# A change to a kernel

A Trainium2 kernel in raw Bass. Each change is traced through the code before it is run; then its result is given, and at the end why.

## The inputs

From the reference program:

~~~python
D_MODEL = 1024
BATCH = 1
SEQ = 256
DEPTH = 1
NSA_WIDTH = D_MODEL // 2
POOL_WIDTH = D_MODEL // 4
SGU_WIDTH = D_MODEL // 4
MIX_WIDTH = NSA_WIDTH + POOL_WIDTH + SGU_WIDTH
NSA_HEADS = 8
NSA_KV_GROUPS = 2
HEADS_PER_GROUP = NSA_HEADS // NSA_KV_GROUPS
HEAD_DIM = NSA_WIDTH // NSA_HEADS
KV_WIDTH = NSA_KV_GROUPS * HEAD_DIM
GATE_WIDTH = NSA_HEADS * 3
CMP_STRIDE = 16
CMP_LEN = 2 * CMP_STRIDE
CMP_HIDDEN = 2 * HEAD_DIM
SEL_BLOCK = 64
SEL_TOPK = 16
N_LOCAL_SEL = 2
SEL_RATIO = SEL_BLOCK // CMP_STRIDE
SEL_AGG = (1.0, 2.0, 2.0, 2.0, 1.0)
FORCE_SCORE = 1e9
WINDOW = 512
Q_BLOCK = 128
REL_BUCKETS = 32
REL_MAX_DIST = 1024
POOL_WINDOWS = (2, 4, 8, 16)
POOL_GROUPS = len(POOL_WINDOWS)
POOL_CH = POOL_WIDTH // POOL_GROUPS
SGU_GROUPS = 4
SGU_CH = SGU_WIDTH // SGU_GROUPS
SGU_CHUNK = 128
IN_WIDTHS = (NSA_WIDTH, KV_WIDTH, KV_WIDTH, KV_WIDTH, KV_WIDTH, KV_WIDTH, KV_WIDTH,
             GATE_WIDTH, POOL_WIDTH, SGU_WIDTH, SGU_WIDTH)
MEM_LEN = 256
def setup_inputs(seed=0):
    out = dict(first_inputs(seed))
    for name, value in second_inputs(seed + 1).items():
        if name != "x":
            out[name + "_2"] = value
    return out
def setup_inputs(seed=0):
    import zlib
    import numpy as np
    out = dict(_drawn_inputs(seed))
    spreads = {}
    factors = {'cmp_b1': 8.0,
     'cmp_b2': 8.0,
     'sgu_norm_b': 8.0,
     'conv_b': 6.794,
     'norm_mix_2': 5.807,
     'gdn_norm_2': 8.0,
     'dsa_q_norm_2': 8.0,
     'dsa_k_norm_2': 8.0,
     'conv_dw_b_2': 8.0,
     'conv_ln_g_2': 64.0,
     'conv_ln_b_2': 43.938,
     'norm_mem_2': 8.0,
     'norm_cross_2': 8.0,
     'xa_q_norm_2': 8.0,
     'xa_k_norm_2': 8.0,
     'norm_mlp_2': 15.185}
    for name, (base, spread) in spreads.items():
        noise = np.random.default_rng([zlib.crc32(name.encode()), seed]).standard_normal(out[name].shape)
        drawn = base * np.exp(spread * noise) if base else spread * noise
        out[name] = __import__('jax').numpy.asarray(drawn.astype(out[name].dtype))
    for name, factor in factors.items():
        out[name] = (out[name] * factor).astype(out[name].dtype)
    return out
~~~

## The kernel

This version passes the check below. Parts that the changes do not touch are left out, as marked.

~~~python
from contextlib import ExitStack
import numpy as np
import concourse.bass as bass
from concourse import mybir
F32 = mybir.dt.float32
F32R = mybir.dt.float32r
ALU = mybir.AluOpType
ACT = mybir.ActivationFunctionType
AX = mybir.AxisListType.X
P = 128
SEQ = 256
TT = SEQ // P
D = 1024
KD = D // P
EPS = 1e-6
MASKED = -1e30
LARGEST = 3.4e38
HEADS = 8
GROUPS = 2
HG = HEADS // GROUPS
HEAD_ORDER = tuple(g * HG + i for i in range(HG) for g in range(GROUPS))
DK = 64
CMP_STRIDE = 16
CMP_LEN = 32
NCMP = SEQ // CMP_STRIDE - 1
# ... lines 26 to 29 left out
POOL_WINDOWS = (2, 4, 8, 16)
REL_BUCKETS = 32
# ... lines 32 to 37 stand in the diff
DSA_HEADS = 4
DSA_TOPK = 64
# ... lines 40 to 44 left out
def t5_bucket(dist):
# ... lines 46 to 48 left out
    scale = np.float32(np.log(REL_MAX_DIST / exact))
# ... lines 50 to 52 left out
    at, out = 0, {}
# ... lines 54 to 57 left out
PAR, NPAR = columns([
# ... lines 59 to 61 left out
    ("conv_w", FFN_PAIRS * 6), ("conv_b", FFN_PAIRS * 2), ("gdn_conv", 48), ("a_log", 1), ("dt_bias", 1),
    ("gdn_norm", 1), ("w_qb", 512), ("w_qi", 512), ("w_kvb", 128), ("dq_norm", 1), ("dk_norm", 1),
    ("conv_dw", 2 * CONV_TAPS), ("dw_b", 2), ("ln_g", 2), ("ln_b", 2), ("xq_norm", 1), ("xk_norm", 1),
# ... lines 65 to 73 stand in the diff
EPS_VALUES = [EPS, 64 * EPS, P * EPS, 0, 0, 0, 0, 0]
GAIN = {n: i for i, n in enumerate(["mix", "memkv", "mem", "ffn", "mix2", "mem2", "cross", "mlp"])}
def shape_constants():
    c = np.zeros((P, NCON), np.float32)
    def put(name, a):
        lo, hi = CON[name]
        c[:a.shape[0], lo:hi] = a.reshape(a.shape[0], hi - lo)
    i = np.arange(P)
    row, col = i[:, None], i[None, :]
    same = row // CHUNK == col // CHUNK
    r64, c64 = row % CHUNK, np.arange(CHUNK)[None, :]
    put("ident", np.eye(P))
    put("neg_half", np.full((P, 8), -0.5))
# ... lines 87 to 103 stand in the diff
    counts = np.zeros((P, 2, SEQ), np.float32)
# ... lines 105 to 112 stand in the diff
    h = np.zeros((REL_BUCKETS + 1, DIST_COLS), np.float32)
    h[np.where(dist < 0, REL_BUCKETS, t5_bucket(dist)), np.arange(DIST_COLS)] = 1
# ... lines 115 to 136 left out
NORMED = [(n, t, half) for n in ("mix", "memkv", "mem", "mem2", "ffn", "mix2", "cross", "mlp") for t in range(TT)
# ... lines 138 to 140 left out
def plan():
    tiles = []
# ... lines 143 to 150 left out
    tiles.extend((n,) for n in ("q0", "q1", "bias_row", "kcvc", "kskw", "vsvw", "gates_parts", "pool", "gates", "u"))
# ... lines 152 to 155 left out
        tiles.extend(("cmp_s", t, g) for g in range(GROUPS))
# ... lines 157 to 172 left out
    tiles.extend((n,) for n in ("ug0", "ug1", "cq", "ck", "ab_parts", "dq", "dqi", "dk", "abw", "ab"))
# ... lines 174 to 183 left out
    tiles.extend((n, t) for n in ("gu", "gw") for t in range(TT))
# ... lines 185 to 193 left out
            tiles.extend(("row_all", "xk", i) for i in range(2))
# ... lines 195 to 214 left out
    for j in range(MLP_UNITS + MLP_LAG):
        if j < MLP_UNITS:
            units.append(("m1", j))
        if j >= MLP_LAG:
            units.append(("m2", j - MLP_LAG))
    fills = [("s", t, h) for t in range(TT) for h in HEAD_ORDER]
    pairs = ("o", "xq_sums", "ga", "row_d", "kA", "vA")
    for product in ("mv", "o", "out", "wo", "down", "il", "ga", "row_l", "row_d", "ln_mean", "kA", "dl", "vA", "dpT", "out2",
                    "xq_sums", "xwo", "m2"):
        fills += [(product, i) for i in range(1 if product == "ln_mean" else 2 if product in pairs else 4)]
    return tiles, units, fills
def block_kernel(nc, a, out):
    ctx = ExitStack()
    with ctx:
# ... lines 229 to 234 left out
        with nc.sbuf_tensor("x_normed", [P, TT, D], F32) as xn:
# ... lines 236 to 239 left out
        par = sb("par", [P, NPAR])
# ... lines 241 to 246 left out
        with nc.sbuf_tensor("arena", [P, ARENA], F32) as arena:
# ... lines 248 to 254 left out
        def parc(name):
            return par[:, PAR[name][0]:PAR[name][1]]
        def conc(name):
            return con[:, CON[name][0]:CON[name][1]]
        def cut(at, *shape):
            n = int(np.prod(shape))
            assert at + n <= ARENA
            v = arena[:, at:at + n]
            if len(shape) == 1:
                return v
            names = "abcd"[:len(shape)]
            return v.rearrange(f"p ({' '.join(names)}) -> p {' '.join(names)}", **dict(zip(names, shape)))
# ... lines 267 to 272 left out
        def eps_col(v):
            k = CON["eps"][0] + EPS_VALUES.index(v)
            return con[:, k:k + 1]
        ident = conc("ident")
        gains = parc("gains").rearrange("p (s k) -> p s k", k=KD)
        tiles, units, fills = plan()
# ... lines 279 to 281 left out
        tile_full = sem("tile_full")
        tile_read = [sem(f"tile_read{b}") for b in range(NB)]
        acc_full = sem("acc_full")
        acc_read = sem("acc_read")
        unit_loaded = [sem(f"unit_loaded{s}") for s in range(RING)]
        unit_spent = sem("unit_spent")
        def bank(name):
            return banks[TILE[name] % NB]
        def full(name):
            return tile_full, TILE[name] + 1
        def drained(name):
            return tile_read[TILE[name] % NB], TILE[name] // NB + 1
        def reader(name):
            return tile_read[TILE[name] % NB]
        def acc(name):
            return accs[FILL[name] % 4]
        def acc_filled(name):
            return acc_full, FILL[name] + 1
        def acc_drained(name):
            return acc_read, FILL[name] + 1
# ... lines 302 to 353 left out
        rstd_ready = sem("rstd_ready")
# ... lines 355 to 357 left out
        normed = sem("x_normed_ready")
# ... lines 359 to 401 left out
        softplus_ln = sem("softplus_ln_ready")
        decay_sum = sem("decay_summed")
        decay_exp = sem("decay_exps_ready")
        rows_ready = sem("gate_rows_ready")
# ... lines 406 to 422 left out
        qT = cut(0, 4, SEQ)
        toeplitz = cut(1024, HEADS, SEQ)
        pairs = cut(3072, 2, GROUPS, SEQ)
# ... lines 426 to 505 left out
        dsq = cut(2432, 2, SEQ)
        dsk = cut(2944, SEQ)
        w_idx = cut(3968, TT, 4)
        gate_parts = cut(15872, SEQ)
        ab_parts = cut(11840, SEQ)
# ... lines 511 to 524 left out
        gate_rows = cut(15424, 4, SEQ)
        row_tmp = cut(17472, 2, SEQ)
        gate_cols = cut(18496, TT, 4, GDN_HEADS)
# ... lines 528 to 533 stand in the diff
        xv = post_gain[:, :].rearrange("p (s n) -> p s n", s=TT)
        bke, kdec, bv, u_n, wT = [[cut(1024 * i + 512 * t, GDN_HEADS, P) for t in range(TT)] for i in range(5, 10)]
        pair_of = [cut(512 * t, GDN_HEADS, 2, CHUNK) for t in range(TT)]
        qkT = [cut(3200 + 256 * t, GDN_HEADS, CHUNK) for t in range(TT)]
        invT = [cut(2048 + 512 * t, GDN_HEADS, P) for t in range(TT)]
        gamma = [cut(9728 + 256 * t, GDN_HEADS, CHUNK) for t in range(TT)]
        step_s = [[cut(8192 + 512 * n + 256 * t, GDN_HEADS, CHUNK) for t in range(TT)] for n in range(2)]
        l2_sq = xn[:, :, :].rearrange("p t d -> p (t d)").rearrange("p (h t) -> p h t", h=8)
        oT = cut(2048, GDN_HEADS, SEQ)
        o_sq = cut(0, GDN_HEADS, SEQ)
# ... lines 544 to 551 left out
        low_half = [cut(2048 + 512 * i, 2, SEQ) for i in range(2)]
        relu2_s = [cut_split(16448 + 1024 * i, 2, 2, SEQ) for i in range(3)]
# ... lines 554 to 560 stand in the diff
            squared.remove(((post, 1), 0))
            squared.insert(squared.index(((stage, 0), 0)), ((post, 1), 0))
        SQUARED = {n: i + 1 for i, n in enumerate(squared)}
# ... lines 564 to 567 left out
        def stat(name, j=0):
            c = 2 * STATI[name] + j
            return stats[:, c:c + 1]
# ... lines 571 to 601 left out
        def cols(w, lo, n):
            return w[:, :, lo:lo + n]
        def rows(w, i, n=2):
            return w.rearrange("(k p) c -> p k c", p=P)[:, n * i:n * i + n, :]
        def source(u):
# ... lines 607 to 617 left out
            kind, i = u
# ... lines 619 to 673 left out
            def link(ins):
                chain[0] += 1
                ins.then_inc(pool_chain, 1)
                pool.wait_ge(pool_chain, chain[0])
# ... lines 678 to 760 left out
                pool.tensor_copy(pair_of[t][:, :, 1, :], conc("block_eye").unsqueeze(1).broadcast_to([P, GDN_HEADS, CHUNK])
                                 ).then_inc(first_eye, 1)
# ... lines 763 to 792 left out
        def _(act):
            chain = [0]
            def link(ins):
                chain[0] += 1
                ins.then_inc(act_chain, 1)
                act.wait_ge(act_chain, chain[0])
# ... lines 799 to 806 left out
            def drain(name, dst, src, func=ACT.Copy, **kw):
                act.wait_ge(*full(name))
                return act.activation(dst, src, func, **kw)
# ... lines 810 to 841 left out
            act.dma_start(xn[:, :, :], a["mem"].rearrange("(t p) d -> p t d", p=P)).then_inc(mem_in, 16)
            act.wait_ge(*drained(("kcvc",)))
            for g in range(GROUPS):
                src = kcvcT[DK * g:DK * g + DK]
                act.dma_start(pairs[0:DK, :, g, :], src).then_inc(shifted_in, 16)
                act.dma_start(pairs[DK:P, :, g, 0:SEQ - 1], src[:, :, 1:SEQ]).then_inc(shifted_in, 16)
            high_parts(upto("pool"))
            drain(("kskw",), keysT, halves(("kskw",))).then_inc(reader(("kskw",)), 1)
            high_parts(upto("u"))
            drain(("vsvw",), values.rearrange("p j t d -> p t j d"),
                  bank(("vsvw",))[:, :].rearrange("p (t j d) -> p t j d", t=TT, j=2)).then_inc(reader(("vsvw",)), 1)
            drain(("gates_parts",), gate_parts, bank(("gates_parts",))[:, 0:SEQ]).then_inc(reader(("gates_parts",)), 1)
            high_parts(upto("v"))
            drain(("gates",), gates.rearrange("p t h b -> p t (h b)"),
                  bank(("gates",))[:, 0:48].rearrange("p (t n) -> p t n", t=TT), ACT.Sigmoid).then_inc(reader(("gates",)), 1)
            act.wait_ge(mem_in, 16)
# ... lines 858 to 866 stand in the diff
                  ).then_inc(reader(("cmp_parts",)), 1)
            high_rows("memkv")
# ... lines 869 to 874 left out
            drain(("v",), v_g, halves(("v",)), ACT.Gelu_apprx_tanh).then_inc(reader(("v",)), 1)
            high_parts(upto(("mk", 1)))
            def head_exps(t, first, end):
                for n in range(first, end):
                    h = HEAD_ORDER[n]
                    act.wait_ge(first_max, HEADS * t + n + 1)
                    act.wait_ge(*acc_drained(("s", t, h)))
                    for j in range(2):
                        ins = act.activation(probs[t][h][:, j, :], probs[t][h][:, j, :], ACT.Exp, scale=-1.0,
                                             bias=soft[:, t, 0, h, j + 1:j + 2], accum_out=soft[:, t, 1, h, j + 1:j + 2])
# ... lines 885 to 960 left out
            for hp in range(2):
# ... lines 962 to 964 left out
                for t in range(TT):
                    act.wait_ge(neg_max, TT + 2 * hp + t + 1)
                    for j in range(2):
                        h = 2 * hp + j
                        ins = act.activation(mprobs[t][:, h, :], bank(("ms", t, hp))[:, SEQ * j:SEQ * j + SEQ], ACT.Exp,
                                             bias=msoft[:, t, 0, h:h + 1], accum_out=msoft[:, t, 1, h:h + 1])
# ... lines 971 to 993 left out
            def last_tap(j):
                if j >= 3:
                    act.wait_ge(gated, j - 2)
                for g in range(2):
                    act.wait_ge(*drained(("up_half", j, g)))
                    ins = act.activation(conv[j % 3][:, g, :], up_sum[j % 2][:, g, :], ACT.Identity,
                                         scale=cw[:, j, g, 2:3], bias=cb[:, j, g:g + 1])
# ... lines 1001 to 1034 left out
            drain(("ug1",), gate_s, halves(("ug1",)), ACT.Sigmoid).then_inc(reader(("ug1",)), 1)
            high_parts(upto("ck"))
            drain(("cq",), cqT, halves(("cq",))).then_inc(reader(("cq",)), 1)
            high_parts(upto(("qkv", 0)))
            drain(("ck",), ckvT, bank(("ck",))[:, 0:SEQ])
            act.activation(kidxT, bank(("ck",))[:, SEQ:512], ACT.Copy).then_inc(reader(("ck",)), 1)
            high_parts(upto(("qkv", 1)))
            drain(("ab_parts",), ab_parts, bank(("ab_parts",))[:, 0:SEQ]).then_inc(reader(("ab_parts",)), 1)
            drain(("dq",), dqT, halves(("dq",))).then_inc(reader(("dq",)), 1)
            drain(("dqi",), dqiT, halves(("dqi",))).then_inc(reader(("dqi",)), 1)
            drain(("dk",), dkT, bank(("dk",))[:, 0:SEQ])
            act.activation(dv, bank(("dk",))[:, SEQ:SEQ + P].rearrange("p (t d) -> p t d", t=TT), ACT.Copy
# ... lines 1047 to 1061 stand in the diff
            for i in range(2):
                act.wait_ge(*drained(("xk", i)))
                act.activation(xk_sq[:, 2 * i:2 * i + 2, :], xkT[:, 2 * i:2 * i + 2, :], ACT.Square)
            gconv = parc("gdn_conv").rearrange("p (c w) -> p c w", w=4)
            def gdn_last_tap(i):
                name = ("qkv", i)
                act.wait_ge(*full(name))
                for c in range(2):
                    ins = act.activation(qkv[:, 2 * i + c, :], bank(name)[:, SEQ * c:SEQ * c + SEQ], ACT.Copy,
                                         scale=gconv[:, 2 * i + c, 3:4])
# ... lines 1072 to 1077 left out
            for t in range(TT):
                for par in range(2):
                    f = ("il", 2 * t + par)
                    n = P * (t + 1)
                    act.wait_ge(*acc_filled(f))
# ... lines 1083 to 1094 stand in the diff
                high_parts(upto(("qkv", i)) + 2)
                if i == 5:
# ... lines 1097 to 1099 left out
                if i == 1:
                    for n in range(2):
                        drain(("dr", n), exp_decay[:, 2 * n:2 * n + 2, :], halves(("dr", n)), ACT.Exp
                              ).then_inc(reader(("dr", n)), 1)
                    for t in range(TT):
                        f = ("ga", t)
                        act.wait_ge(*acc_filled(f))
                        act.activation(gamma[t], acc(f)[:, 0:SEQ].rearrange("p (h i) -> p h i", h=GDN_HEADS),
                                       ACT.Exp).then_inc(acc_read, 1)
                gdn_silu(i - 1)
                if i == 4:
                    act.wait_ge(silu_done, 4)
                    for c in range(0, 8, 2):
                        ins = act.activation(l2_sq[:, c:c + 2, :], qkv[:, c:c + 2, :], ACT.Square)
                    ins.then_inc(row_squares, 1)
            gdn_silu(5)
            drain(("z", 0), zT[:, 0:2, :], halves(("z", 0)), ACT.Silu).then_inc(reader(("z", 0)), 1)
            drain(("z", 1), zT[:, 2:4, :], halves(("z", 1)), ACT.Silu).then_inc(reader(("z", 1)), 1)
            high_parts(upto(("out2", MIX_ORDER[0])))
            act.wait_ge(*acc_drained(("ln_mean", 0)))
            act.activation(conv_sq, conv_y, ACT.Square).then_inc(conv_sq_ready, 1)
            name = ("ln_var",)
            drain(name, conv_sq[:, 0, :], bank(name)[:, 0:SEQ], ACT.Sqrt, scale=1.0 / SEQ, bias=eps_col(EPS)
# ... lines 1123 to 1130 left out
            def sparse_exps(t):
                for par in range(2):
                    act.wait_ge(d_max, 2 * t + par + 1)
                    act.wait_ge(*acc_drained(("dl", 2 * t + par)))
                    for j in range(2):
                        h = 2 * j + par
                        ins = act.activation(dprobs[t][:, h, :], dprobs[t][:, h, :], ACT.Exp, scale=-1.0,
                                             bias=dsoft[:, t, 0, h:h + 1],
# ... lines 1139 to 1164 left out
            for c in range(2):
                ins = act.activation(mixT[:, 6 + c, :], conv_y[:, c, :], ACT.Silu, scale=parc("ln_g")[:, c:c + 1],
                                     bias=parc("ln_b")[:, c:c + 1])
# ... lines 1168 to 1243 left out
        def _(dve):
            chain = [0]
            def link(ins):
                chain[0] += 1
                ins.then_inc(dve_chain, 1)
                dve.wait_ge(dve_chain, chain[0])
# ... lines 1250 to 1259 left out
            def summed(name):
                dve.wait_ge(squares, SQUARED[name, 1])
                dve.scalar_tensor_tensor(out=stat(name), in0=stat(name), scalar=D * EPS, in1=stat(name, 1), op0=ALU.add,
                                         op1=ALU.add).then_inc(sums_ready, 1)
# ... lines 1264 to 1335 left out
            def score_heads(t, first, end):
                n = P * (t + 1)
                for h in HEAD_ORDER[first:end]:
# ... lines 1339 to 1346 left out
                    ins.then_inc(acc_read, 1)
            def compressed_scores(t):
                for g in range(GROUPS):
# ... lines 1350 to 1352 left out
                    dve.tensor_tensor(cmp_p[:, t, hs, 0:NCMP],
                                      bank(name)[:, 0:HG * NCMP].rearrange("p (h c) -> p h c", h=HG),
                                      cmp_bias[:, t, hs, :], ALU.add).then_inc(reader(name), 1)
                dve.wait_ge(*drained(("cmp_s", t, 0)))
                dve.wait_ge(*drained(("cmp_s", t, 1)))
                link(dve.tensor_reduce(soft[:, t, 0, :, 0], cmp_p[:, t, :, 0:NCMP], AX, ALU.max))
                link(dve.tensor_scalar(soft[:, t, 0, :, 0], soft[:, t, 0, :, 0], MASKED / 2, -1.0, ALU.max, ALU.mult))
                dve.tensor_tensor(cmp_p[:, t, :, 0:NCMP], cmp_p[:, t, :, 0:NCMP],
                                  soft[:, t, 0, :, 0:1].broadcast_to([P, HEADS, NCMP]), ALU.add).then_inc(neg_max, 1)
# ... lines 1362 to 1367 stand in the diff
                    low_rows("memkv", t, half)
            low_parts(upto(("mk", 0)))
            score_heads(1, 0, 4)
            for t in range(TT):
                dve.wait_ge(*drained(("v",)))
                link(dve.bn_stats(v_moments[:, t, :], v_g[:, t, :]))
                dve.bn_aggr(stats[:, 2 * STATI[("sgu", t)]:2 * STATI[("sgu", t)] + 2], v_moments[:, t, :]).then_inc(sgu_stat, 1)
# ... lines 1375 to 1575 left out
            def conv_taps(first, end):
                y = conv_y[:, 0, :]
                for w in range(first, min(end, CONV_TAPS)):
                    src = y_pad[:, 0, w:w + SEQ]
# ... lines 1580 to 1596 left out
            def gdn_taps(i):
                name = ("qkv", i)
                dve.wait_ge(tap3, i + 1)
                for s in (1, 2, 3):
                    for c in range(2):
                        o = qkv[:, 2 * i + c, s:SEQ]
                        ins = dve.scalar_tensor_tensor(out=o, in0=bank(name)[:, SEQ * c:SEQ * c + SEQ - s],
                                                       scalar=gconv[:, 2 * i + c, 3 - s:4 - s], in1=o, op0=ALU.mult,
                                                       op1=ALU.add)
# ... lines 1606 to 1625 stand in the diff
            dve.tensor_copy(gate_cols, bank(("cols",))[:, 0:32].rearrange("p (t k h) -> p t k h", t=TT, k=4)
                            ).then_inc(reader(("cols",)), 1)
            low_parts(upto(("qkv", 3)))
            dve.wait_ge(*drained(("abw",)))
            for t in range(TT):
                for par in range(2):
                    dve.wait_ge(*acc_drained(("il", 2 * t + par)))
# ... lines 1633 to 1653 left out
            def row_inverse(tag):
                roots = ROOTS[tag][2]
# ... lines 1656 to 1691 left out
            dve.wait_ge(*acc_filled(f))
# ... lines 1693 to 1695 left out
            ins.then_inc(acc_read, 1)
# ... lines 1697 to 1703 left out
                return bank(name)[:, 0:SEQ].rearrange("p (h i) -> p h i", h=GDN_HEADS)
            for kind in ("kk", "qk"):
                for t in range(TT):
                    name = (kind, t)
                    dve.wait_ge(*full(name))
                    dve.wait_ge(*acc_drained(("ga", t)))
                    dve.tensor_tensor(pair_of[t][:, :, 0, :] if kind == "kk" else qkT[t], blocks_of(name), gamma[t], ALU.mult
                                      ).then_inc(reader(name), 1)
            topk_rounds(1, 2)
            def keys_by_token(t):
                f = ("kA", t)
                dve.wait_ge(*drained(("cols",)))
                dve.wait_ge(*acc_filled(f))
                dve.tensor_tensor(bke[t], acc_heads(f), col(t, 1), ALU.mult)
                dve.tensor_tensor(kdec[t], acc_heads(f), col(t, 2), ALU.mult).then_inc(acc_read, 1)
            def values_by_token(t):
                f = ("vA", t)
                dve.wait_ge(*acc_filled(f))
                dve.tensor_tensor(bv[t], acc_heads(f), col(t, 0), ALU.mult).then_inc(acc_read, 1)
            def conv_scaled():
                dve.wait_ge(*drained(("ln_var",)))
                link(dve.reciprocal(conv_sq[:, 0, :], conv_sq[:, 0, :]))
                dve.tensor_tensor(conv_y, conv_y, conv_sq[:, 0:1, :].broadcast_to([P, 2, SEQ]), ALU.mult).then_inc(conv_norm, 1)
# ... lines 1727 to 1759 left out
            signs = conc("signs").rearrange("p (l i) -> p l i", l=LEVELS)
# ... lines 1761 to 1852 left out
            scale_tile("cross", 0)
            turned_tile("cross", 0)
# ... lines 1855 to 1857 left out
            scale_tile("cross", 1)
            turned_tile("cross", 1)
# ... lines 1860 to 1863 left out
                dve.tensor_scalar(xq_root[:, hp], acc(("xq_sums", hp))[:, 0:4].rearrange("p (t j) -> p t j", t=TT),
                                  P * EPS, None, ALU.add).then_inc(acc_read, 1)
# ... lines 1866 to 1945 left out
        def _(pe):
            def open_tile(name):
                i = TILE[name]
                if i >= NB:
                    pe.wait_ge(tile_read[i % NB], i // NB)
                return banks[i % NB]
# ... lines 1952 to 1974 left out
            def summed(lo, n):
                return conc("sum_parts")[:, lo:lo + n]
# ... lines 1977 to 2157 left out
            def head_rows(h):
                return slice(DK * (h // HG), DK * (h // HG) + DK)
# ... lines 2160 to 2186 left out
            def compress_out():
# ... lines 2188 to 2193 left out
                for j in range(4):
                    for g in range(GROUPS):
                        ins = pe.matmul(ps[32 * j:32 * j + NCMP, 64 + DK * g:64 + DK * g + DK],
                                        cmp_hT[:, 1, NCMP * g:NCMP * g + NCMP], w2[:, 1, :], start=True, stop=True)
# ... lines 2198 to 2209 stand in the diff
                        score_pair(0, i)
            def within_v(step):
# ... lines 2212 to 2427 left out
            ins.then_inc(tile_full, 1)
# ... lines 2429 to 2439 stand in the diff
                pe.wait_ge(acc_read, FILL[f] - 3)
                return acc(f)
            pe.wait_ge(*drained(("dqi",)))
            for t in range(TT):
                for par in range(2):
# ... lines 2445 to 2450 left out
                    ins.then_inc(acc_full, 1)
            split_pair(("qkv", 1), "mix2")
            def pick_row(p, n=P):
# ... lines 2454 to 2488 stand in the diff
            def sum_rows(ps, row, group, squared, start=False, stop=False):
                return pe.matmul(ps[32 * group:32 * group + 32, 0:SEQ], row, squared, start=start, stop=stop)
            def row_col(i):
# ... lines 2492 to 2522 stand in the diff
            ps = open_acc(("ln_mean", 0))
            for c in range(2):
                ins = pe.matmul(ps[:, 0:SEQ], conc("ones"), conv_y[:, c, :], start=(c == 0), stop=(c == 1))
            ins.then_inc(acc_full, 1)
            qT2, kT2, vT2 = qkv[:, 0:4, :], qkv[:, 4:8, :], qkv[:, 8:12, :]
            pe.wait_ge(*acc_drained(("row_l", 3)))
# ... lines 2529 to 2552 left out
            def sparse_probs(t):
                pe.wait_ge(d_weighed, t + 1)
                for par in range(2):
# ... lines 2556 to 2560 left out
                    ins.then_inc(acc_full, 1)
            def sparse_mixed():
                ps = open_tile(("do",))
                pe.wait_ge(*acc_drained(("dpT", 3)))
# ... lines 2565 to 2570 left out
            def four(name, lhs, rhs):
                ps = open_tile(name)
# ... lines 2573 to 2578 stand in the diff
            key_products("qk", qT2)
            by_token("kA", kT2)
# ... lines 2581 to 2643 left out
            for n in range(NCHUNK):
# ... lines 2645 to 2667 left out
                if n:
                    for h in range(GDN_HEADS):
                        pe.matmul(ps[:, CHUNK * h:CHUNK * h + CHUNK], state[(n - 1) % 2][:, h, :],
                                  qeT[:, h, CHUNK * n:CHUNK * n + CHUNK], start=(h == 0), stop=False)
                for h in range(GDN_HEADS):
                    ins = pe.matmul(ps[:, CHUNK * h:CHUNK * h + CHUNK], v_new[r, h, :], qkT[t][r, h, :],
# ... lines 2674 to 2698 stand in the diff
                             lambda n, p, kk, t: act_s["out2"][p][:, 2 * pair[n] + kk, P * t:P * t + P],
                             lambda n: low_there(("mix", "out2", pair[n])), lambda: rows_T("cross", 0))
# ... lines 2701 to 2706 left out
                    ins = token_tile_of_pair(ps, "cross", ("xq", 0), t, c)
# ... lines 2708 to 2821 left out
    both = {}
# ... lines 2823 to 2885 left out
~~~

## The check

Each version is built for the chip and then run in the instruction-level simulator with its race detector on. The run must end, and the outputs must be finite and agree with the reference within bounds. A version can fail by a data race, a semaphore race, a deadlock, NaN or inf, wrong values, a read of memory that it has not written, or a refusal by the build. The simulator fills memory that was never written with NaN and refuses most reads of bytes that still belong to an earlier tile.

## Change 1, to the kernel above

~~~diff
--- before.py
+++ after.py
@@ -32,6 +32,7 @@
 REL_MAX_DIST = 1024
 DIST_COLS = 2 * SEQ
 GDN_HEADS = 4
+GATES = 64
 CHUNK = 64
 NCHUNK = SEQ // CHUNK
 LEVELS = 6
@@ -65,9 +66,9 @@
 ])
 CON, NCON = columns([
     ("ident", 128), ("neg_half", 8), ("eps", 8), ("root_scale", 1), ("root_bias", 1), ("pick_col", 64),
-    ("signs", LEVELS * CHUNK), ("block_eye", CHUNK), ("later", CHUNK), ("neg_pick", 4), ("half_col", 32), ("block_ones", 128),
+    ("signs", LEVELS * CHUNK), ("block_eye", CHUNK), ("later", CHUNK), ("neg_pick", 4), ("half_col", 34), ("block_ones", 128),
     ("ones", 128), ("inv_count", 512), ("chunk_keep", SEQ),
-    ("sum_parts", 32),
+    ("sum_parts", 40),
 ])
 CON_FIRST = CON["root_bias"][1]
 PAR_FIRST = PAR["gains"][1]
@@ -87,17 +88,19 @@
     put("eps", np.tile(np.array(EPS_VALUES, np.float32), (P, 1)))
     c[:, CON["pick_col"][0] + 32] = 1
     kind, group = i % 32, i // 32
-    sparse = (kind == 3) | (kind == 4)
-    put("root_scale", np.where(kind == 0, P, np.where(kind == 2, 1 / P, np.where(sparse & (group == 2), 1 / 64, 1)))[:, None])
-    put("root_bias", np.where(kind == 0, P * EPS, np.where(sparse & (group < 2), 64 * EPS, EPS))[:, None])
-    put("half_col", (np.arange(32)[None, :] == 3 + row // 64).astype(np.float32))
+    queries = (kind < 2) & (group < 2)
+    cross = ((kind == 2) | (kind == 7)) & (group % 2 == 1)
+    sparse = (kind > 2) & (kind < 7)
+    put("root_scale", np.where(queries, P, np.where(cross, 1 / P, np.where(sparse & (group == 2), 1 / 64, 1)))[:, None])
+    put("root_bias", np.where(queries, P * EPS, np.where(sparse & (group == 0), 64 * EPS, EPS))[:, None])
+    put("half_col", (np.arange(34)[None, :] == 5 + row // 64).astype(np.float32))
     put("signs", np.stack([
         (r64 == c64).astype(np.float32)
         - ((r64 // (2 * n) == c64 // (2 * n)) & (r64 % (2 * n) >= n) & (c64 % (2 * n) < n))
         for n in (2 ** level for level in range(LEVELS))], 1))
     put("block_eye", (r64 == c64).astype(np.float32))
     put("later", np.where(c64 >= r64, 0, MASKED))
-    put("neg_pick", -(row == np.arange(4)[None, :]).astype(np.float32))
+    put("neg_pick", -(row % 32 == np.arange(4)[None, :]).astype(np.float32))
     put("block_ones", same.astype(np.float32))
     put("ones", np.ones((P, P)))
     t = np.arange(SEQ)
@@ -105,8 +108,8 @@
     for g, w in enumerate(POOL_WINDOWS):
         counts[64 * (g % 2):64 * (g % 2) + 64, g // 2] = np.float32(1) / np.minimum(t + 1, w).astype(np.float32)
     put("inv_count", counts)
-    put("chunk_keep", np.tile((t % CHUNK != 0).astype(np.float32), (4, 1)))
-    put("sum_parts", np.tile(np.eye(32), (4, 1)))
+    put("chunk_keep", np.tile((t % CHUNK != 0).astype(np.float32), (GATES, 1)))
+    put("sum_parts", np.tile(np.eye(32), (4, 2))[:, 0:40])
     return c
 def bucket_one_hots():
     dist = np.arange(DIST_COLS) - (SEQ - 1)
@@ -528,6 +531,8 @@
         state = [cut(at, GDN_HEADS, P) for at in (18528, 512)]
         v_new = cut(19040, GDN_HEADS, P)
         a_rate = cut(19552, 1)
+        gate_par = cut(19554, 2)
+        head_params = par[0:4, PAR["a_log"][0]:PAR["dt_bias"][1]]
         kbT = cut(20480, GDN_HEADS, SEQ)
         qeT = cut(21504, GDN_HEADS, SEQ)
         exp_decay = hT[:, 0:GDN_HEADS, :]
@@ -554,7 +559,7 @@
         xk_sq = mixT[:, 0:4, :]
         root_rows = cut(17984, 2, SEQ)
         ROOTS = {"all": (conc("root_scale"), conc("root_bias"), root_rows[:, 0, :]),
-                 "o": (1.0 / P, eps_col(EPS), root_rows[:, 1, :])}
+                 "o": (1.0 / P, eps_col(EPS)[0:64], root_rows[0:64, 1, :])}
         STATI = {n: i for i, n in enumerate(STATS)}
         squared = [(n, j) for n in STATS if n[0] != "sgu" for j in range(2 if n in SUMMED else 1)]
         for post, stage in BY_TILE[:3]:
@@ -858,9 +863,8 @@
             for t in range(TT):
                 square(("memkv", t), xn[:, t, :])
             drain(("pool",), pool_a[:, :, 16:272], halves(("pool",))).then_inc(reader(("pool",)), 1)
-            for t in range(TT):
-                act.wait_ge(rstd_ready, STATI[("memkv", t)] + 1)
-                act.activation(xn[:, t, :], xn[:, t, :], ACT.Copy, scale=stat(("memkv", t))).then_inc(normed, 1)
+            act.wait_ge(rstd_ready, STATI[("memkv", 0)] + 1)
+            act.activation(xn[:, 0, :], xn[:, 0, :], ACT.Copy, scale=stat(("memkv", 0))).then_inc(normed, 1)
             drain(("u",), uT, halves(("u",)), ACT.Gelu_apprx_tanh).then_inc(reader(("u",)), 1)
             high_parts(upto(("mk", 0)))
             drain(("cmp_parts",), cmp_parts, bank(("cmp_parts",))[:, 0:2 * P].rearrange("p (v d) -> p v d", v=2)
@@ -1047,15 +1051,17 @@
                            ).then_inc(reader(("dk",)), 1)
             name = ("abw",)
             drain(name, w_idx, bank(name)[:, 0:8].rearrange("p (t n) -> p t n", t=TT), ACT.Copy, scale=1.0 / 16
-                  ).then_inc(reader(name), 1)
+                  )
+            act.activation(gate_par[0:GATES, :], bank(name)[0:GATES, 8:10], ACT.Copy).then_inc(reader(name), 1)
             act.wait_ge(rows_cleared, 1)
-            drain(("ab",), row_tmp[0:4, 0, :], bank(("ab",))[0:4, 0:SEQ], ACT.Identity, bias=parc("dt_bias")[0:4, :])
-            act.activation(gate_rows[0:4, 0, :], bank(("ab",))[0:4, SEQ:512], ACT.Sigmoid).then_inc(reader(("ab",)), 1)
+            act.wait_ge(*drained(name))
+            drain(("ab",), row_tmp[0:GATES, 0, :], bank(("ab",))[0:GATES, 0:SEQ], ACT.Identity, bias=gate_par[0:GATES, 1:2])
+            act.activation(gate_rows[0:GATES, 0, :], bank(("ab",))[0:GATES, SEQ:512], ACT.Sigmoid).then_inc(reader(("ab",)), 1)
             act.wait_ge(*drained(("ab",)))
-            link(act.activation(row_tmp[0:4, 1, :], row_tmp[0:4, 0, :], ACT.Abs))
-            link(act.activation(row_tmp[0:4, 1, :], row_tmp[0:4, 1, :], ACT.Exp, scale=-1.0))
-            act.activation(a_rate[0:4, :], parc("a_log")[0:4, :], ACT.Exp)
-            act.activation(row_tmp[0:4, 1, :], row_tmp[0:4, 1, :], ACT.Ln, bias=1.0).then_inc(softplus_ln, 1)
+            link(act.activation(row_tmp[0:GATES, 1, :], row_tmp[0:GATES, 0, :], ACT.Abs))
+            link(act.activation(row_tmp[0:GATES, 1, :], row_tmp[0:GATES, 1, :], ACT.Exp, scale=-1.0))
+            act.activation(a_rate[0:GATES, :], gate_par[0:GATES, 0:1], ACT.Exp)
+            act.activation(row_tmp[0:GATES, 1, :], row_tmp[0:GATES, 1, :], ACT.Ln, bias=1.0).then_inc(softplus_ln, 1)
             act.wait_ge(*drained(("dk",)))
             act.activation(dsq, dqT, ACT.Square)
             act.activation(dsk, dkT, ACT.Square)
@@ -1083,12 +1089,12 @@
                     act.activation(relu_l[t][par], acc(f)[:, 0:2 * n].rearrange("p (j s) -> p j s", j=2), ACT.Relu
                                    ).then_inc(acc_read, 1)
             act.wait_ge(decay_sum, 1)
-            link(act.activation(row_tmp[0:4, 0, :], gate_rows[0:4, 3, :], ACT.Exp))
-            act.activation(gate_rows[0:4, 2, :], gate_rows[0:4, 2, :], ACT.Exp).then_inc(decay_exp, 1)
+            link(act.activation(row_tmp[0:GATES, 0, :], gate_rows[0:GATES, 3, :], ACT.Exp))
+            act.activation(gate_rows[0:GATES, 2, :], gate_rows[0:GATES, 2, :], ACT.Exp).then_inc(decay_exp, 1)
             def row_root(tag):
                 scale, bias, roots = ROOTS[tag]
                 name = ("row_sum", tag)
-                drain(name, roots, bank(name)[:, 0:SEQ], ACT.Sqrt, scale=scale, bias=bias).then_inc(reader(name), 1)
+                drain(name, roots, bank(name)[0:roots.shape[0], 0:SEQ], ACT.Sqrt, scale=scale, bias=bias).then_inc(reader(name), 1)
             for i in range(1, 6):
                 if i == 1:
                     gdn_last_tap(1)
@@ -1362,6 +1368,9 @@
             score_heads(0, 0, 4)
             low_parts(upto("v"))
             score_heads(0, 4, HEADS)
+            dve.wait_ge(rstd_ready, STATI[("memkv", 1)] + 1)
+            dve.wait_ge(normed, NORMED.index(("memkv", 0, 0)) + 1)
+            dve.tensor_scalar(xn[:, 1, :], xn[:, 1, :], stat(("memkv", 1)), None, ALU.mult).then_inc(normed, 1)
             drain_norm("memkv")
             for t in range(TT):
                 for half in range(2):
@@ -1606,20 +1615,20 @@
                     if s < 3:
                         link(ins)
                 ins.then_inc(reader(name), 1)
-            u_row, ln_row = row_tmp[0:4, 0, :], row_tmp[0:4, 1, :]
-            dec, last_less = gate_rows[0:4, 3, :], gate_rows[0:4, 2, :]
+            u_row, ln_row = row_tmp[0:GATES, 0, :], row_tmp[0:GATES, 1, :]
+            dec, last_less = gate_rows[0:GATES, 3, :], gate_rows[0:GATES, 2, :]
             dve.wait_ge(softplus_ln, 1)
             link(dve.scalar_tensor_tensor(out=ln_row, in0=u_row, scalar=0.0, in1=ln_row, op0=ALU.max, op1=ALU.add))
-            link(dve.tensor_scalar(ln_row, ln_row, a_rate[0:4, :], -1.0, ALU.mult, ALU.mult))
-            link(dve.tensor_tensor_scan(dec, conc("chunk_keep")[0:4, :], ln_row, 0.0, ALU.mult, ALU.add))
+            link(dve.tensor_scalar(ln_row, ln_row, a_rate[0:GATES, :], -1.0, ALU.mult, ALU.mult))
+            link(dve.tensor_tensor_scan(dec, conc("chunk_keep")[0:GATES, :], ln_row, 0.0, ALU.mult, ALU.add))
             def by_chunk(v):
                 return v.rearrange("p (n i) -> p n i", n=NCHUNK)
-            dve.tensor_tensor(by_chunk(last_less), by_chunk(dec)[:, :, CHUNK - 1:CHUNK].broadcast_to([4, NCHUNK, CHUNK]),
+            dve.tensor_tensor(by_chunk(last_less), by_chunk(dec)[:, :, CHUNK - 1:CHUNK].broadcast_to([GATES, NCHUNK, CHUNK]),
                               by_chunk(dec), ALU.subtract).then_inc(decay_sum, 1)
             gdn_taps(0)
             low_parts(upto(("qkv", 2)))
             dve.wait_ge(decay_exp, 1)
-            dve.tensor_tensor(gate_rows[0:4, 1, :], gate_rows[0:4, 0, :], u_row, ALU.mult).then_inc(rows_ready, 1)
+            dve.tensor_tensor(gate_rows[0:GATES, 1, :], gate_rows[0:GATES, 0, :], u_row, ALU.mult).then_inc(rows_ready, 1)
             gdn_taps(1)
             conv_taps(27, CONV_TAPS)
             dve.wait_ge(*full(("cols",)))
@@ -2198,12 +2207,13 @@
                 ins.then_inc(tile_full, 1)
             def compressed_heads(t):
                 pe.wait_ge(*drained(("cmp_kv",)))
-                for g in range(GROUPS):
-                    ps = open_tile(("cmp_s", t, g))
-                    for i in range(HG):
-                        ins = pe.matmul(ps[:, NCMP * i:NCMP * i + NCMP], qT[head_rows(HG * g), i, P * t:P * t + P],
+                tiles_of = [open_tile(("cmp_s", t, g)) for g in range(GROUPS)]
+                for i in range(HG):
+                    for g in range(GROUPS):
+                        ins = pe.matmul(tiles_of[g][:, NCMP * i:NCMP * i + NCMP], qT[head_rows(HG * g), i, P * t:P * t + P],
                                         cmp_kT[head_rows(HG * g), :], start=True, stop=True)
-                    ins.then_inc(tile_full, 1)
+                        if i == HG - 1:
+                            ins.then_inc(tile_full, 1)
             def within_u(step):
                 if step == 11:
                     for i in range(2, 4):
@@ -2429,11 +2439,16 @@
             pe.wait_ge(*drained(("ab_parts",)))
             ps = open_tile(("abw",))
             for t in range(TT):
-                ins = pe.matmul(ps[:, 4 * t:4 * t + 4], ab_parts[:, P * t:P * t + P], summed(8, 4), start=True, stop=True)
+                pe.matmul(ps[:, 4 * t:4 * t + 4], ab_parts[:, P * t:P * t + P], summed(8, 4), start=True, stop=True)
+            for g in range(2):
+                ins = pe.matmul(ps[32 * g:32 * g + 32, 8:10], ident[0:4, 2 * g:2 * g + 32],
+                                head_params, start=True, stop=True)
             ins.then_inc(tile_full, 1)
             ps = open_tile(("ab",))
             for n in range(2):
-                ins = pe.matmul(ps[0:4, SEQ * n:SEQ * n + SEQ], summed(4 * n, 4), ab_parts, start=True, stop=True)
+                for g in range(2):
+                    ins = pe.matmul(ps[32 * g:32 * g + 32, SEQ * n:SEQ * n + SEQ], summed(4 * n + 2 * g, 32), ab_parts,
+                                    start=True, stop=True)
             ins.then_inc(tile_full, 1)
             split_pair(("qkv", 0), "mix2")
             def open_acc(f):
@@ -2454,35 +2469,48 @@
                 return ident[:, p:p + 1].broadcast_to([P, n])
             def in_chunk(half):
                 return slice(CHUNK * half, CHUNK * half + CHUNK)
+            def group_rows(g):
+                return slice(32 * g, 32 * g + 32)
+            def pick_in_group(g, r, n=P):
+                return ident[group_rows(g), 32 * g + r:32 * g + r + 1].broadcast_to([32, n])
             def gate_row(tag, kind):
-                for i in range(2):
-                    ps = open_tile((tag, i))
+                tiles_of = [open_tile((tag, i)) for i in range(2)]
+                for j in range(2):
+                    for i in range(2):
+                        ins = pe.matmul(tiles_of[i][:, SEQ * j:SEQ * j + SEQ], pick_in_group(i, j), gate_rows[group_rows(i), kind, :],
+                                        start=True, stop=True)
+                        if j:
+                            ins.then_inc(tile_full, 1)
+            def decay_differences():
+                tiles_of = [open_acc(("ga", t)) for t in range(TT)]
+                for ps in tiles_of:
+                    pe.matmul(ps[:, 0:SEQ].rearrange("p (h i) -> p h i", h=GDN_HEADS), ident,
+                              conc("later").unsqueeze(1).broadcast_to([P, GDN_HEADS, CHUNK]), start=True, stop=False)
+                for turn in range(2):
                     for j in range(2):
-                        ins = pe.matmul(ps[:, SEQ * j:SEQ * j + SEQ], pick_row(2 * i + j), gate_rows[:, kind, :],
-                                        start=True, stop=True)
-                    ins.then_inc(tile_full, 1)
-            def decay_differences(t):
-                ps = open_acc(("ga", t))
-                pe.matmul(ps[:, 0:SEQ].rearrange("p (h i) -> p h i", h=GDN_HEADS), ident,
-                          conc("later").unsqueeze(1).broadcast_to([P, GDN_HEADS, CHUNK]), start=True, stop=False)
-                for h in range(GDN_HEADS):
-                    for half in range(2):
-                        dec = gate_rows[:, 3, P * t + CHUNK * half:P * t + CHUNK * half + CHUNK]
-                        o = ps[in_chunk(half), CHUNK * h:CHUNK * h + CHUNK]
-                        pe.matmul(o, pick_row(h, CHUNK), dec, start=False, stop=False)
-                        ins = pe.matmul(o, dec, conc("neg_pick")[:, h:h + 1].broadcast_to([P, CHUNK]), start=False,
-                                        stop=(h == GDN_HEADS - 1))
-                ins.then_inc(acc_full, 1)
+                        for half in range(2):
+                            for t in range(TT):
+                                g = (t + turn) % 2
+                                h = 2 * g + j
+                                at = P * t + CHUNK * half
+                                dec = gate_rows[group_rows(g), 3, at:at + CHUNK]
+                                o = tiles_of[t][in_chunk(half), CHUNK * h:CHUNK * h + CHUNK]
+                                pe.matmul(o, pick_in_group(g, j, CHUNK), dec, start=False, stop=False)
+                                ins = pe.matmul(o, dec, conc("neg_pick")[group_rows(g), j:j + 1].broadcast_to([32, CHUNK]),
+                                                start=False, stop=(turn == 1 and j == 1))
+                                if turn == 1 and j == 1 and half == 1:
+                                    ins.then_inc(acc_full, 1)
             pe.wait_ge(decay_sum, 1)
             gate_row("dr", 3)
-            for t in range(TT):
-                decay_differences(t)
+            decay_differences()
             pe.wait_ge(rows_ready, 1)
             ps = open_tile(("cols",))
+            heads_at = ident[0:GATES, 0:GATES].rearrange("p (g c) -> p g c", g=2)[:, :, 0:2]
             for t in range(TT):
                 for kind in range(4):
                     at = 16 * t + 4 * kind
-                    ins = pe.transpose(ps[:, at:at + 4], gate_rows[0:4, kind, P * t:P * t + P], ident[0:4, 0:4])
+                    ins = pe.transpose(ps[:, at:at + 4].rearrange("p (g c) -> p g c", g=2), gate_rows[0:GATES, kind, P * t:P * t + P],
+                                       heads_at)
             ins.then_inc(tile_full, 1)
             for i in range(2, 6):
                 split_pair(("qkv", i), "mix2")
@@ -2492,31 +2520,35 @@
                 return conc("pick_col")[:, 32 - i:64 - i]
             pe.wait_ge(row_squares, 1)
             ps = open_tile(("row_sum", "all"))
-            for i, squared in enumerate((l2_sq[:, 0:4, :], l2_sq[:, 4:8, :])):
-                for q in range(4):
-                    sum_rows(ps, row_col(i), q, squared[:, q, :], start=(i == 0))
-            for q, squared in enumerate((dsq[:, 0, :], dsq[:, 1, :], dsk)):
-                sum_rows(ps, conc("half_col"), q, squared)
-            for q in range(4):
-                ins = sum_rows(ps, row_col(2), q, xk_sq[:, q, :], stop=True)
-            ins.then_inc(tile_full, 1)
+            half_col = conc("half_col")
+            for j in range(2):
+                for g in range(4):
+                    sum_rows(ps, row_col(j), g, l2_sq[:, 2 * g + j, :], start=(j == 0))
+            sum_rows(ps, half_col[:, 2:34], 0, dsq[:, 0, :])
+            sum_rows(ps, row_col(2), 1, xk_sq[:, 0, :])
+            sum_rows(ps, half_col[:, 2:34], 2, dsk, stop=True)
+            sum_rows(ps, row_col(2), 3, xk_sq[:, 2, :])
+            sum_rows(ps, half_col[:, 0:32], 0, dsq[:, 1, :], stop=True)
+            sum_rows(ps, row_col(7), 1, xk_sq[:, 1, :], stop=True)
+            sum_rows(ps, row_col(7), 3, xk_sq[:, 3, :], stop=True).then_inc(tile_full, 1)
             split_pair(("z", 0), "mix2")
             pe.wait_ge(row_roots["all"], 1)
             roots = ROOTS["all"][2]
-            for i in range(4):
-                ps = open_acc(("row_l", i))
-                for j in range(2):
-                    h = 2 * i + j
-                    ins = pe.matmul(ps[:, SEQ * j:SEQ * j + SEQ], pick_row(32 * (h % 4) + h // 4), roots, start=True, stop=True)
-                ins.then_inc(acc_full, 1)
-            for i, groups in enumerate(((0, 1), (2,))):
-                ps = open_acc(("row_d", i))
-                for n, q in enumerate(groups):
-                    for half in range(2):
-                        ins = pe.matmul(ps[in_chunk(half), SEQ * n:SEQ * n + SEQ], pick_row(32 * q + 3 + half, CHUNK), roots,
-                                        start=True, stop=True)
-                ins.then_inc(acc_full, 1)
+            tiles_of = [open_acc(("row_l", i)) for i in range(4)]
+            for j in range(2):
+                for i in range(4):
+                    ins = pe.matmul(tiles_of[i][:, SEQ * j:SEQ * j + SEQ], pick_in_group(i, j), roots[group_rows(i), :],
+                                    start=True, stop=True)
+                    if j:
+                        ins.then_inc(acc_full, 1)
             gate_row("br", 0)
+            tiles_of = [open_acc(("row_d", i)) for i in range(2)]
+            for i, n, half in ((0, 0, 0), (1, 0, 0), (0, 0, 1), (0, 1, 0), (0, 1, 1), (1, 0, 1)):
+                g = 2 * i
+                ins = pe.matmul(tiles_of[i][in_chunk(half), SEQ * n:SEQ * n + SEQ], pick_in_group(g, 3 + 2 * n + half, CHUNK),
+                                roots[group_rows(g), :], start=True, stop=True)
+                if half and n == 1 - i:
+                    ins.then_inc(acc_full, 1)
             split_pair(("z", 1), "mix2")
             pe.wait_ge(conv_out_low, 1)
             pe.wait_ge(conv_out, 1)
@@ -2573,6 +2605,14 @@
                 for h in range(GDN_HEADS):
                     ins = pe.matmul(ps[:, P * h:P * h + P], lhs(h), rhs(h), start=True, stop=True)
                 ins.then_inc(tile_full, 1)
+            def broadcast_rows(name, groups, rows, src):
+                tiles_of = [open_tile((*name, i)) for i in range(2)]
+                for j in range(2):
+                    for i, g in enumerate(groups):
+                        ins = pe.matmul(tiles_of[i][:, SEQ * j:SEQ * j + SEQ], pick_in_group(g, rows[j]), src[group_rows(g), :],
+                                        start=True, stop=True)
+                        if j:
+                            ins.then_inc(tile_full, 1)
             for i in range(2):
                 pe.wait_ge(*drained(("br", i)))
             key_products("kk", kbT)
@@ -2674,25 +2714,17 @@
                                     start=(n == 0 and h == 0), stop=(h == GDN_HEADS - 1))
                 ins.then_inc(tile_full, 1)
                 if n == 2:
-                    for i in range(2):
-                        ps = open_tile(("row_all", "xk", i))
-                        for j in range(2):
-                            ins = pe.matmul(ps[:, SEQ * j:SEQ * j + SEQ], pick_row(32 * (2 * i + j) + 2), roots,
-                                            start=True, stop=True)
-                        ins.then_inc(tile_full, 1)
+                    broadcast_rows(("row_all", "xk"), (1, 3), (2, 7), roots)
             out2_part(2)
             pe.wait_ge(row_squares, 2)
             ps = open_tile(("row_sum", "o"))
-            for q in range(4):
-                ins = sum_rows(ps, row_col(0), q, o_sq[:, q, :], start=True, stop=True)
+            for j in range(2):
+                for g in range(2):
+                    ins = sum_rows(ps, row_col(j), g, o_sq[:, 2 * g + j, :], start=(j == 0), stop=(j == 1))
             ins.then_inc(tile_full, 1)
             out2_part(4)
             pe.wait_ge(row_roots["o"], 1)
-            for i in range(2):
-                ps = open_tile(("row_all", "o", i))
-                for j in range(2):
-                    ins = pe.matmul(ps[:, SEQ * j:SEQ * j + SEQ], pick_row(32 * (2 * i + j)), ROOTS["o"][2], start=True, stop=True)
-                ins.then_inc(tile_full, 1)
+            broadcast_rows(("row_all", "o"), (0, 1), (0, 1), ROOTS["o"][2])
             out2_part(len(out2_steps))
             pair = MIX_ORDER[2:]
             split_last_units([("out2", c) for c in pair], False,
~~~

### Trace

1. Hunks in order.
- Constants: `GATES = 64`; `half_col` 32 to 34 columns, `sum_parts` 32 to 40; new root scale and bias masks, `neg_pick` modulo 32, `chunk_keep` on 64 rows.
- Arena: `gate_par = cut(19554, 2)`, `head_params` (a view of `par`), `ROOTS["o"]` on 64 partitions.
- ACT: memkv tile 1 scaling removed; `gate_par` drained from the `abw` bank; gate rows widened to 64 partitions; `row_root` drains `roots.shape[0]` rows.
- DVE: scales `xn[:, 1, :]` and increments `normed`; gate arithmetic on 64 partitions.
- PE: `compressed_heads` interleaves two banks; `abw`, `ab`, `gate_row`, `decay_differences`, `cols`, `row_sum`, `row_l`, `row_d` and `row_all` are rebuilt with groups of 32 rows; `br` now precedes `row_d`.

2. Constant shapes. `put` reshapes to `hi - lo`. `half_col` is (128,34), `sum_parts` is `np.tile(eye(32),(4,2))[:, 0:40]` = (128,40), and `chunk_keep` is (64,256). All fit. The largest slice, `summed(4*1+2*1, 32)`, takes columns 6 to 37, below 40. `row_col(7)` takes `pick_col[:, 25:57]`, whose column 32 lands at position 7. Growth is 40 bytes a partition.

3. `ab`. For n=0, g=0 output rows 0,1 are a-heads 0,1. For g=1, columns 2.. give heads 2,3 at PSUM rows 32,33. For n=1, offsets 4 and 6 give the b parts. M=32, so rows 0 to 63 are all written before `bank(("ab",))[0:GATES, ...]` is read. Rows 2 to 31 of each group hold other sums from `ab_parts`, which was drained on all 128 partitions and already contracted over all of them, so they are finite.

4. `abw`. `ident[0:4, 2g:2g+32]` has K=4, M=32; the rhs `par[0:4, a_log..dt_bias]` is two adjacent columns. For g=0, row m gets head m; for g=1, rows 32,33 get heads 2,3; the rest are 0. The output is columns 8:10, clear of 0:8. `start=True` clears bits, not data, per the Trainium skill's PSUM page, so columns 0:8 survive. Does PE read `par` before its DMA lands? PE waits `drained(("ab_parts",))`, incremented by ACT after `last_tap` has read the conv columns of the later part of `par`. That read needs the load, so the order carries over to PE, unless the later part comes in several DMAs; those load lines are left out.

5. `gate_par`. ACT's second read of the bank carries the increment; `act.wait_ge(*drained(name))` still has `name = ("abw",)` and precedes the bias read. Bytes 19554..19555 lie past `v_new` (19040..19551) and `a_rate` (19552), and past `relu2_s` (last ends 19520). Earlier occupants under left-out cuts cannot be checked.

6. Extra gate rows: can they make inf? Bias 0, `a_rate` = exp(0) = 1, softplus ≥ 0, so the scan only decreases within a chunk. `dec_last - dec` ≤ 0 and both exps are ≤ 1. A finite value times a zero pick adds nothing. This closes.

7. Broadcast into `[GATES, NCHUNK, CHUNK]` matches `dec` on 64 partitions. `rows_cleared` is waited before ACT writes `gate_rows` and `row_tmp`, and DVE follows `softplus_ln`.

8. `gate_row`. i=0: partitions 0:32, rows 0,1, heads 0,1; i=1: partitions 32:64, heads 2,3. The increments come at j=1, i=0 then 1, in tile order. Each bank sees one row group.

9. `decay_differences`. Each bank is started by the `ident` matmul with K=128 over all partitions and 256 columns, setting its bits, so later ones add. Turn 0: t=0 uses g=0 (heads 0,1), t=1 uses g=1 (heads 2,3); turn 1 swaps. All eight (h, half) pairs per t appear once. `neg_pick[group_rows(g), j]` is -1 at row 32g+j, as needed. The last increments are at turn 1, j=1, half 1, t=0 then t=1: `acc_full` order is ga0, ga1.

10. Does one bank meet two row tiles at once? The tensor page of the Trainium skill and its PSUM page allow different row tiles to run together and report a collision in one bank × quadrant. Bank 0 passes from row group 0 to group 1 at the turn. The last group 0 writes are half 1 (partitions 64:128), then two group 1 matmuls into bank 1, then group 1 into bank 0 half 0. The last group 0 write of that half lies six matmuls before the first group 1 write of it, with four group 1 matmuls in between on the row group that the new write must use. Matmuls complete in order. Likewise at bank 1, though there only two of the six are on the row group that the new write must use. No overlap in one bank × quadrant, though no semaphore separates them.

11. `cols`. lhsT is `gate_rows[0:64]` (K=64, M=128); the moving operand takes `ident` columns 0,1,32,33, giving 4 outputs as (2,2). Head order 2g+c matches `p t k h`. Could a transpose with a 64-by-4 selection be refused? The stated rule is `out = in.T @ identity`; shapes agree and the output is fp32. The Trainium skill does not say the identity must be square. This stays open at low weight.

12. `row_sum all`. Each group starts once (j=0), then accumulates. Group 0: rows 0,1 q; 3,4 from `half_col[:, 2:34]` with `dsq[0]`; 5,6 from `[:, 0:32]` with `dsq[1]`. Group 1: q heads 2,3, xk0 at 2, xk1 at 7. Group 2: k, `dsk` at 3,4. Group 3: k, xk2 at 2, xk3 at 7. Masks: queries (P, P·EPS) in groups 0,1; k (1, EPS); cross (1/P, EPS) in groups 1,3; sparse group 0 (1, 64·EPS), group 2 (1/64, EPS). These are the old values for each quantity.

13. Readers: `row_l` i picks group i, rows 0,1 = squares 2i+j. `row_d` picks `3+2n+half` in group 2i. Its increments fire for (0,1,1) and (1,0,1), in order and last for each. `xk` picks groups 1,3 rows 2,7. `o` picks rows 0,1 of groups 0,1 in a 64-partition root. All match.

14. Opening order. `row_l` 3 waits for every earlier fill, none of which needs `row_l`. `row_d` 1 needs `row_l` 0 and 1 read. `br` opened before `row_d` needs the readers of the tiles NB earlier. If a reader sat behind `row_d` on DVE there would be a cycle; those lines are left out, but `gdn_taps` naturally precede that read. The paired openings in `broadcast_rows` and `compressed_heads` increment `tile_full` in order, one row group per bank.

15. memkv. DVE waits `rstd_ready` for tile 1, which follows ACT's square of `xn[:, 1, :]`, then `normed` for tile 0, so the two increments are ordered. ACT's `high_rows` depends on DVE past `score_heads(0, 4, HEADS)`. PE's score pairs 2 and 3 run in `within_u`, before the `v` product. No printed wait closes a loop. The wait inside `high_rows` is left out.

16. Weighing. Every remap traced agrees with its reader, and the counts stay in order. The riskiest new access is the bank shared by two row groups in `decay_differences`, closed by `g = (t + turn) % 2` together with in-order matmul completion; next come the selection transpose and the moved `br`. The forecast is that the version passes.

Verdict before the run: it passes the check (chance of passing: 77 in 100).

### Result

The version failed with a data race.

~~~text
PsumBankConflict: PSUM bank conflict (core 0): PE WRITE(acc2) and the earlier PE WRITE(acc2) both use PSUM bank 6, partitions 0-31, and nothing orders them: the earlier instruction is PE instruction #2831 and engine PE is only synchronized with PE instructions through #2763. PSUM collision: two Tensor Engine matmuls from different row tiles (stationary operands at SBUF partitions 0 and 32, tiling mode 32x64) write the same PSUM bank quadrant (partitions 0-63 and 0-63) without ordering. The PE array runs different row tiles of one tiling mode concurrently; on trn2 this is NRT error 1004 (PSUM_COLLISION) at 4 or more fp32 columns per matmul and silently wrong sums at 1-2 columns.
Prior Instruction I-6801 :  PE Matmult out=[dt.float32@acc2_set+64:[[512, 64], [1, 64]]] in=[dt.float32@con_set+723:[[1824, 32], [0, 64]], dt.float32@arena_set+16192:[[26624, 32], [1, 64]]] start_tensor_calc=False stop_tensor_calc=False tile_size=(32, 64) tile_position=(0, 0) 
Current Instruction I-6808 :  PE Matmult out=[dt.float32@acc2_set+128:[[512, 64], [1, 64]]] in=[dt.float32@arena_set+868160:[[26624, 32], [1, 64]], dt.float32@con_set+58400:[[1824, 32], [0, 64]]] start_tensor_calc=False stop_tensor_calc=False tile_size=(32, 64) tile_position=(32, 0) 
~~~

## Trying a fix

The message names PE against PE on bank 6. Its prior write, I-6801, takes column 723 of `con`, `neg_pick` column 1, and `dec` at arena 16192: turn 0, `j` 1, `half` 0, `t` 0, row tile 0. I-6808 reads partition 32: turn 1, `j` 0, `half` 0, `t` 0, row tile 32. Both write partitions 0-63 of `acc2`, the `("ga", 0)` bank. The line `g = (t + turn) % 2` moves each bank to the other row tile at the turn. Step 10 relied on in-order completion, which does not keep concurrent tiles apart. A repair has to supply a completion wait between the turns. One increment on turn 0's last matmul covers both banks. The other printed new groups keep one row tile per bank.

~~~diff
--- before.py
+++ after.py
@@ -407,4 +407,5 @@
         decay_exp = sem("decay_exps_ready")
         rows_ready = sem("gate_rows_ready")
+        decay_turned = sem("decay_turned")
         rows_cleared = sem("row_tiles_cleared")
         kb_ready = sem("kb_ready")
@@ -2501,4 +2502,7 @@
                                 if turn == 1 and j == 1 and half == 1:
                                     ins.then_inc(acc_full, 1)
+                    if turn == 0:
+                        ins.then_inc(decay_turned, 1)
+                        pe.wait_ge(decay_turned, 1)
             pe.wait_ge(decay_sum, 1)
             gate_row("dr", 3)
~~~

Turn 0's last matmul carries the increment, and PE waits for it before the first turn 1 matmul, so every write from the old row tile is complete in both banks. The wait needs only PE's own issued work and cannot deadlock; `acc_full` keeps its counts. The patch takes one more semaphore out of a total that is not printed. The selection transpose for `cols` and the moved `br` tiles come later and may hide a second fault. Chance of passing: 80 in 100.

The patched version stopped with an error in the simulator.

~~~text
ValueError: I-6827: in transpose mode, the moving operand (rhs / identity) has 4 elements per partition, fewer than its 64 partitions. The simulator supports that only with bfloat16 data and 128 partitions in it and in out, the one case measured on a chip; otherwise give it as many elements per partition as partitions
~~~

### A second try, on top of the first

The run shows that the first cause was right: the conflict on bank 6 is gone, and a second fault that it hid now shows. The message names the moving operand of a transpose, with 4 elements per partition on 64 partitions. That is `heads_at`, `ident[0:GATES, 0:GATES]` cut to columns 0, 1, 32 and 33, passed to `pe.transpose` for `("cols",)`. The old call had 4 elements on 4 partitions; the change widened the rows to `GATES` but kept four outputs. Step 11 left this open. A repair can pick four rows without transpose mode, or move all 64 columns and remap the reader. A plain matmul, `gate_rows.T @ heads_at`, gives the same columns in place and leaves the DVE reader alone. No other transpose is printed.

~~~diff
--- before.py
+++ after.py
@@ -2514,6 +2514,6 @@
                 for kind in range(4):
                     at = 16 * t + 4 * kind
-                    ins = pe.transpose(ps[:, at:at + 4].rearrange("p (g c) -> p g c", g=2), gate_rows[0:GATES, kind, P * t:P * t + P],
-                                       heads_at)
+                    ins = pe.matmul(ps[:, at:at + 4].rearrange("p (g c) -> p g c", g=2), gate_rows[0:GATES, kind, P * t:P * t + P],
+                                    heads_at, start=True, stop=True)
             ins.then_inc(tile_full, 1)
             for i in range(2, 6):
~~~

A plain matmul has no such rule for its moving operand. Each of the eight products writes its own four columns with `start=True` and accumulates nothing. All 64 rows of the four kinds are written and finite, so zero weights add nothing, and the fp32 picks match those `gate_row` already makes. Counts stay the same. The risk left is a later fault: the moved `br` opening or the root rows. Chance of passing: 81 in 100.

The patched version passed the check.

The runs confirm both faults: with the wait alone the simulator went on to refuse the transpose, and with the plain matmul as well the version passed. The patched version was not run on a chip. The wait cures the collision and gives up any overlap of turn 0's last matmuls with turn 1's first. It is not the only possible repair, as the first try has it: matmuls with K=128, as before the change, would also keep one row tile in the bank. The second edit gives up transpose mode for `("cols",)` and keeps its four-column layout. Both edits keep the change's 32-row groups.

## Why change 1 failed

The deciding rule is on the Trainium skill's PSUM page: different row tiles may not write one bank quadrant at once, and software must synchronise them. Disjoint columns do not help. Before change 1 the operands had K=128, one row tile. The hazard is real on trn2; whether the six matmuls between the pair prevent an overlap on a chip is not run and unclear. The second rule is the simulator's own limit on transpose mode; what a chip does with this transpose is not shown by these runs.

The trace in hindsight. Step 10 went wrong. It found the right bank, turn and rule, and its count of six intervening matmuls, four on row group 1, is right. It then closed with "No overlap in one bank × quadrant, though no semaphore separates them", which takes distance and completion in order for ordering. The printed loop shows no wait between turn 0 and turn 1, which was enough to forecast a race. Step 16 repeated the error by naming `g = (t + turn) % 2` as the closing line; that line sets off the fault.

Step 11 asked the right question, whether a 64-by-4 selection could be refused, and left it open at low weight. The run after the first try refused it. Agreement of the shapes under `out = in.T @ identity` settles a plain matmul, which the patched version uses, and does not settle transpose mode.

Step 6 is too broad in saying that the extra gate rows have bias 0 and `a_rate` 1: in group 0, `ident[0:4, 0:32]` also puts the parameters of heads 2 and 3 on rows 2 and 3. Those rows hold those heads' sums too, and no group 0 pick selects them, so neither fault comes from there.

Step 5 calls 19554 and 19555 bytes; they are fp32 columns of the arena, and its comparison of the ranges is unaffected.

Step 14 is loose: `pe.wait_ge(acc_read, FILL[f] - 3)` waits only through the fill four places earlier, so `row_l` 3 does not wait for `row_l` 0 to 2. No deadlock follows from that, and the patched version ran to its end.

To carry over. When K=128 matmuls are cut into smaller row tiles, list for each PSUM bank and quadrant the row tiles that write it. If there is more than one of one tiling mode, require a semaphore wait or an explicit drain that orders their writes, or give each row tile its own bank, and do not accept issue distance, disjoint columns or in-order completion instead.
